# RWKV chunk matmuls re-placed over the four 64×64 PE quarters: score layout, block transposes, inverse reload and state chain

A Trainium2 kernel in Tile, reviewed for correctness before it was run.

## The reference

~~~python
import jax, jax.numpy as jnp
from jax import lax
import numpy as np
D_MODEL = 4096
BATCH = 1
SEQ = 256
DEPTH = 1
D_MIX = D_MODEL
RWKV_W = D_MIX // 2
CONV_W = D_MIX - RWKV_W
HEAD_SIZE = 64
N_HEADS = RWKV_W // HEAD_SIZE
LORA_W = 96
LORA_A = 96
CONV_K = 31
NORM_EPS = 1e-6
LN_EPS = 1e-5
GN_EPS = 1e-5 * HEAD_SIZE
SHIFT_COLS = 3 * RWKV_W + LORA_W + LORA_A
IN_COLS = SHIFT_COLS + RWKV_W + 2 * CONV_W + CONV_W
kernel_name = "hybrid_rwkv7_conformer_parallel"
def rms_norm(x, g):
    xf = x.astype(jnp.float32)
    y = xf * lax.rsqrt(jnp.mean(xf * xf, axis=-1, keepdims=True) + NORM_EPS)
    return (y * g.astype(jnp.float32)).astype(x.dtype)
def layer_norm(x, g, b):
    xf = x.astype(jnp.float32)
    mu = jnp.mean(xf, axis=-1, keepdims=True)
    var = jnp.mean(jnp.square(xf - mu), axis=-1, keepdims=True)
    y = (xf - mu) * lax.rsqrt(var + LN_EPS)
    return (y * g.astype(jnp.float32) + b.astype(jnp.float32)).astype(x.dtype)
def rwkv7_recurrence(r, w, k, v, kk, a):
    B, T, H, N = r.shape
    tm = lambda z: jnp.moveaxis(z, 1, 0)
    seq = (tm(r), tm(w), tm(k), tm(v), tm(kk), tm(kk * a))
    def step(S, inp):
        r_t, w_t, k_t, v_t, kk_t, b_t = inp
        sa = jnp.einsum('bhij,bhj->bhi', S, -kk_t)
        S = S * w_t[:, :, None, :] + sa[..., None] * b_t[:, :, None, :] + v_t[..., None] * k_t[:, :, None, :]
        y_t = jnp.einsum('bhij,bhj->bhi', S, r_t)
        return S, y_t
    S0 = jnp.zeros((B, H, N, N), jnp.float32)
    _, ys = lax.scan(step, S0, seq)
    return jnp.moveaxis(ys, 0, 1)
def setup_inputs(seed: int = 0) -> dict:
    key = jax.random.key(seed)
    ks = jax.random.split(key, 24)
    f32 = jnp.float32
    nrm = lambda k, s, sc: jax.random.normal(k, s, f32) * sc
    return {
        "x": nrm(ks[0], (BATCH, SEQ, D_MODEL), 1.0),
        "norm_pre_g": 1.0 + nrm(ks[1], (D_MODEL,), 0.02),
        "w_in": nrm(ks[2], (D_MODEL, IN_COLS), D_MODEL ** -0.5),
        "mu_shift": jax.random.uniform(ks[3], (SHIFT_COLS,), f32, 0.0, 1.0),
        "w0": jax.random.uniform(ks[4], (RWKV_W,), f32, -5.5, -0.5),
        "w_lora_up": nrm(ks[5], (LORA_W, RWKV_W), 0.5 * LORA_W ** -0.5),
        "a0": nrm(ks[6], (RWKV_W,), 0.1),
        "a_lora_up": nrm(ks[7], (LORA_A, RWKV_W), 0.5 * LORA_A ** -0.5),
        "k_k": 0.85 + nrm(ks[8], (RWKV_W,), 0.02),
        "k_a": 1.0 + nrm(ks[9], (RWKV_W,), 0.02),
        "r_k": nrm(ks[10], (N_HEADS, HEAD_SIZE), 0.1),
        "lnx_g": 1.0 + nrm(ks[11], (RWKV_W,), 0.02),
        "lnx_b": nrm(ks[12], (RWKV_W,), 0.01),
        "conv_w": nrm(ks[13], (CONV_K, CONV_W), CONV_K ** -0.5),
        "conv_b": nrm(ks[14], (CONV_W,), 0.01),
        "cln_g": 1.0 + nrm(ks[15], (CONV_W,), 0.02),
        "cln_b": nrm(ks[16], (CONV_W,), 0.01),
        "w_pw2": nrm(ks[17], (CONV_W, CONV_W), CONV_W ** -0.5),
        "b_pw2": nrm(ks[18], (CONV_W,), 0.01),
        "w_out": nrm(ks[19], (D_MIX, D_MODEL), D_MIX ** -0.5),
        "norm_post_g": 1.0 + nrm(ks[20], (D_MODEL,), 0.02),
    }
def hybrid_layer(x, norm_pre_g, w_in, mu_shift, w0, w_lora_up, a0, a_lora_up, k_k, k_a, r_k,
                 lnx_g, lnx_b, conv_w, conv_b, cln_g, cln_b, w_pw2, b_pw2, w_out, norm_post_g):
    B, T, _ = x.shape
    f32 = jnp.float32
    h = rms_norm(x, norm_pre_g)
    proj = jnp.einsum('btd,dc->btc', h, w_in)
    c0 = SHIFT_COLS
    c1 = c0 + RWKV_W
    c2 = c1 + CONV_W
    c3 = c2 + CONV_W
    rwkv_in, g_rwkv, glu_v, glu_g, g_conv = jnp.split(proj, [c0, c1, c2, c3], axis=-1)
    prev = jnp.pad(rwkv_in, ((0, 0), (1, 0), (0, 0)))[:, :-1]
    xs = rwkv_in + (prev - rwkv_in) * mu_shift
    r, k, v, w_low, a_low = jnp.split(xs, [RWKV_W, 2 * RWKV_W, 3 * RWKV_W, 3 * RWKV_W + LORA_W], axis=-1)
    w_log = -jax.nn.softplus(-(w0 + jnp.tanh(w_low) @ w_lora_up).astype(f32)) - 0.5
    decay = jnp.exp(-jnp.exp(w_log))
    a = jax.nn.sigmoid((a0 + a_low @ a_lora_up).astype(f32))
    hs = lambda z: z.astype(f32).reshape(B, T, N_HEADS, HEAD_SIZE)
    r_h, k_f, v_h, a_h, w_h = hs(r), hs(k), hs(v), hs(a), hs(decay)
    k_k_h = k_k.astype(f32).reshape(N_HEADS, HEAD_SIZE)
    k_a_h = k_a.astype(f32).reshape(N_HEADS, HEAD_SIZE)
    kk = k_f * k_k_h
    kk = kk / jnp.maximum(jnp.linalg.norm(kk, axis=-1, keepdims=True), 1e-12)
    k_h = k_f * (1.0 + (a_h - 1.0) * k_a_h)
    y = rwkv7_recurrence(r_h, w_h, k_h, v_h, kk, a_h)
    mu = jnp.mean(y, axis=-1, keepdims=True)
    var = jnp.mean(jnp.square(y - mu), axis=-1, keepdims=True)
    y = ((y - mu) * lax.rsqrt(var + GN_EPS)).reshape(B, T, RWKV_W)
    y = y * lnx_g.astype(f32) + lnx_b.astype(f32)
    bonus = jnp.sum(r_h * k_h * r_k.astype(f32), axis=-1, keepdims=True) * v_h
    y = (y + bonus.reshape(B, T, RWKV_W)).astype(x.dtype)
    y_rwkv = y * jax.nn.silu(g_rwkv)
    u = glu_v * jax.nn.sigmoid(glu_g)
    u_pad = jnp.pad(u, ((0, 0), (CONV_K - 1, 0), (0, 0)))
    c = lax.conv_general_dilated(u_pad, conv_w[:, None, :].astype(u.dtype), window_strides=(1,),
                                 padding='VALID', dimension_numbers=('NWC', 'WIO', 'NWC'),
                                 feature_group_count=CONV_W) + conv_b
    c = jax.nn.silu(layer_norm(c, cln_g, cln_b))
    c = jnp.einsum('btc,ce->bte', c, w_pw2) + b_pw2
    y_conv = c * jax.nn.silu(g_conv)
    mix = jnp.concatenate([y_rwkv, y_conv], axis=-1)
    out = jnp.einsum('btc,cd->btd', mix, w_out)
    return x + rms_norm(out, norm_post_g)
def reference(x, norm_pre_g, w_in, mu_shift, w0, w_lora_up, a0, a_lora_up, k_k, k_a, r_k,
              lnx_g, lnx_b, conv_w, conv_b, cln_g, cln_b, w_pw2, b_pw2, w_out, norm_post_g):
    for _ in range(DEPTH):
        x = hybrid_layer(x, norm_pre_g, w_in, mu_shift, w0, w_lora_up, a0, a_lora_up, k_k, k_a, r_k,
                         lnx_g, lnx_b, conv_w, conv_b, cln_g, cln_b, w_pw2, b_pw2, w_out, norm_post_g)
    return x
_first_inputs = setup_inputs
def setup_inputs(seed=0):
    import zlib
    import numpy as np
    out = dict(_first_inputs(seed))
    spreads = {}
    factors = {'w_lora_up': 3.366,
     'k_k': 6.77,
     'k_a': 3.873,
     'lnx_g': 4.916,
     'lnx_b': 8.0,
     'conv_b': 7.293,
     'cln_g': 6.324,
     'cln_b': 8.0,
     'b_pw2': 8.0,
     'norm_post_g': 3.997}
    for name, (base, spread) in spreads.items():
        noise = np.random.default_rng([zlib.crc32(name.encode()), seed]).standard_normal(out[name].shape)
        drawn = base * np.exp(spread * noise) if base else spread * noise
        out[name] = __import__('jax').numpy.asarray(drawn.astype(out[name].dtype))
    for name, factor in factors.items():
        out[name] = (out[name] * factor).astype(out[name].dtype)
    return out
_narrow_inputs = setup_inputs
def setup_inputs(seed=0):
    out = dict(_narrow_inputs(seed))
    wider = {'k_k': 6.96,
     'lnx_g': 4.58,
     'lnx_b': 5.54,
     'cln_g': 4.64,
     'cln_b': 7.91,
     'b_pw2': 5.46,
     'norm_post_g': 3.27}
    for name, times in wider.items():
        mean = out[name].mean()
        out[name] = (mean + times * (out[name] - mean)).astype(out[name].dtype)
    return out
_drawn_inputs = setup_inputs
def setup_inputs(seed=0):
    import zlib
    import numpy as np
    out = dict(_drawn_inputs(seed))
    spreads = {}
    factors = {}
    for name, (base, spread) in spreads.items():
        noise = np.random.default_rng([zlib.crc32(name.encode()), seed]).standard_normal(out[name].shape)
        drawn = base * np.exp(spread * noise) if base else spread * noise
        out[name] = __import__('jax').numpy.asarray(drawn.astype(out[name].dtype))
    for name, factor in factors.items():
        out[name] = (out[name] * factor).astype(out[name].dtype)
    return out
~~~

## The kernel before

This version passed the check below.

Parts that the change does not touch are left out, as marked.

~~~python
from contextlib import ExitStack
import numpy as np
import concourse.bass as bass
import concourse.tile as tile
from concourse import mybir
from concourse._compat import with_exitstack
F32 = mybir.dt.float32
F32R = mybir.dt.float32r
AF = mybir.ActivationFunctionType
ALU = mybir.AluOpType
AX = mybir.AxisListType
PSUM = bass.MemoryType.PSUM
DRAM = bass.MemoryType.DRAM
P = 128
T = 256
D = 4096
W = 2048
NK = D // P
LORA = 96
CK = 31
CH = 32
NCH = T // CH
BN = 512
KC = 2
COL = dict(r=0, k=2048, v=4096, low=6144, g=6336, gv=8384, gg=10432, gc=12480)
PT = 2
RL0 = (BN + 2 * LORA) // 2
WARM = 9
SLACK = 0.0
CREDIT = 1500.0
HI_LEAD, LO_LEAD = 4, 3
MANUAL = {mybir.EngineType.PE, mybir.EngineType.DVE, mybir.EngineType.Activation}
DECAY = float(np.exp(-0.5))
PV = {}
# ... lines 35 to 40 left out
PV_N = _o
CS = {}
_o = 0
for _n, _w in (("ident", 128), ("mask", 128), ("mean", 128), ("rst", NCH * (CH + 1)),
               ("bones", 128), ("eye", 16 * CH)):
    CS[_n] = (_o, _o + _w)
    _o += _w
CS_N = _o
def constants():
    c = np.zeros((P, CS_N), np.float32)
    p = np.arange(P)
    a, b = CS["ident"]
    c[:, a:b] = np.eye(P)
    a, b = CS["mask"]
    s = (p % CH)[:, None]
    j = np.arange(CH)[None, :]
    c[:, a:b] = np.concatenate([j >= s, j > s, j > s, j >= s], axis=1)
    a, b = CS["bones"]
    c[:, a:b] = (p[:, None] // 64) == (p[None, :] // 64)
    a, b = CS["mean"]
    c[:, a:b] = 1.0 / W
    a, b = CS["rst"]
    c[:, a:b] = (np.arange(NCH * (CH + 1)) % (CH + 1) != 0)[None, :]
    a, b = CS["eye"]
    l = np.arange(16)[None, :, None] % 8
    k = np.arange(CH)[None, None, :]
    c[:, a:b] = (k == 4 * l + (p // 32)[:, None, None]).reshape(P, 16 * CH)
    return c
class Meter:
# ... lines 70 to 84 left out
def dve_cost(name, args, kw):
    n = _free(kw["in_"] if "in_" in kw else (kw["out"] if "out" in kw else args[0]))
    if name == "reciprocal":
        return 6.3 * n + 70
# ... lines 89 to 92 left out
    return 1.04 * n + 70
_table = [None]
def act_cost(name, args, kw):
    t = kw["func"]
    ns = 0.0
    if t not in (AF.Copy, AF.Identity, AF.Square) and t != _table[0]:
        _table[0] = t
        ns = 1290.0
    ap = sum(not isinstance(kw.get(k, 1.0), float) for k in ("scale", "bias"))
    return 0.84 * _free(kw["out"]) + 90 + 93 * ap + ns
def pe_cost(name, args, kw):
# ... lines 104 to 106 left out
    if args[1].dtype == F32R:
        return 0.417 * n + 3.0
    return max(1.69 * n, 80.0) if args[1].shape[0] == P else 45.0
class Side:
    def __init__(self, meters, turn):
# ... lines 112 to 126 left out
    def step(self):
        self.turn()
        pe = self.meters[-1].ns
        for i, m in enumerate(self.meters[:-1]):
            self.base[i] = max(self.base[i], pe - m.ns - CREDIT)
        room = lambda: all(m.ns + b < pe + SLACK for m, b in zip(self.meters[:-1], self.base))
        lanes = sorted(self.lanes)
        while lanes and room():
            lanes = [l for l in lanes if room() and self.one(l) == 0]
    def drain(self, cond):
        while cond():
            self.turn()
            if all([self.one(l) == "wait" for l in sorted(self.lanes)]):
                assert not cond()
    def busy(self):
        return any(self.lanes.values())
@with_exitstack
def hybrid(ctx: ExitStack, tc, a, out):
# ... lines 145 to 147 left out
    vec = Meter(nc.vector, dve_cost)
    pe = Meter(nc.tensor, pe_cost)
    one = ctx.enter_context(tc.tile_pool(name="one", bufs=1))
    wp = ctx.enter_context(tc.tile_pool(name="wp", bufs=3))
    xp = ctx.enter_context(tc.tile_pool(name="xp", bufs=1))
    cvp = ctx.enter_context(tc.tile_pool(name="cvp", bufs=1))
    ptp = ctx.enter_context(tc.tile_pool(name="ptp", bufs=2))
    dr = ctx.enter_context(tc.tile_pool(name="dr", bufs=1, space=DRAM))
    ps_acc = ctx.enter_context(tc.tile_pool(name="ps_acc", bufs=4, space=PSUM))
    ps_tp = ctx.enter_context(tc.tile_pool(name="ps_tp", bufs=2, space=PSUM))
    ps_ch = ctx.enter_context(tc.tile_pool(name="ps_ch", bufs=1, space=PSUM))
    c_dr = dr.tile([4, P, 2, 512], F32, name="c_dr")
    y_dr = dr.tile([8, P, 512], F32, name="y_dr")
    sgc_dr = dr.tile([4, P, 1024], F32, name="sgc_dr")
    n_dr = dr.tile([8, 4, 8, CH, CH], F32, name="n_dr")
    x_dr = dr.tile([8, 4, 8, CH, CH], F32, name="x_dr")
    cst = one.tile([P, CS["bones"][0]], F32, name="cst")
    pv = one.tile([P, PV_N], F32, name="pv")
    mlow = one.tile([LORA, 2], F32, name="mlow")
# ... lines 167 to 170 left out
    omu = one.tile([P, 48], F32, name="omu")
    oka = one.tile([P, 16], F32, name="oka")
    omlow = one.tile([LORA, 2], F32, name="omlow")
    eps = one.tile([P, 3], F32, name="eps")
    rstd = one.tile([P, 2], F32, name="rstd")
    lowh = one.tile([LORA, 2, T], F32R, name="lowh")
    lowl = one.tile([LORA, 2, T], F32R, name="lowl")
    bones = one.tile([P, P], F32R, name="bones")
    ident = cs("ident")
    def load_params():
        nc.sync.dma_start(out=cst, in_=a["cst"][:, 0:CS["bones"][0]])
        rw["bones"] = rw["pool"].tile([P, P], F32, name="c_sq", bufs=1)
# ... lines 183 to 185 left out
    def derive_params():
        hi_of(bones, rw["bones"])
        mu0, mu1 = PV["mu"]
        vec.tensor_scalar(out=omu, in0=pv[:, mu0:mu1], scalar1=-1.0, scalar2=1.0, op0=ALU.mult, op1=ALU.add)
        k0, k1 = PV["k_a"]
        vec.tensor_scalar(out=oka, in0=pv[:, k0:k1], scalar1=-1.0, scalar2=1.0, op0=ALU.mult, op1=ALU.add)
        vec.tensor_scalar(out=omlow, in0=mlow, scalar1=-1.0, scalar2=1.0, op0=ALU.mult, op1=ALU.add)
    def turn():
        tpn[0] -= tpf[0]
        tpf[0] = 0
    side = Side((vec, sca, pe), turn)
    st = {}
    rw = {}
# ... lines 199 to 201 left out
    def tp_get(shape):
        tpn[0] += 1
        return ps_tp.tile(shape, F32, name="tp")
# ... lines 205 to 207 left out
    def pt_get(shape):
        ptn[0] += 1
        return ptp.tile(shape, F32, name="pt")
# ... lines 211 to 215 left out
    def tp_wait():
        while tpn[0] >= 2:
            yield "wait"
    def hi_of(hi, src):
        act(out=hi, in_=src, func=AF.Copy)
    def lo_of(lo, src, hi):
        vec.tensor_tensor(out=lo, in0=src, in1=hi.bitcast(F32), op=ALU.subtract)
    xT_v = a["xT"].rearrange("(kt p) t -> p kt t", p=P)
    xk_v = a["x"].rearrange("(tt p) d -> p tt d", p=P)
    XTAG = ["c_ar", "c_q", "c_bkt", "c_uv"]
    def x_load(i):
        if i % 2 == 0:
            st["xc"] = rw["pool"].tile([P, 8, T + 1], F32, name=XTAG[i // 2], bufs=1)
        t = st["xc"][:, 4 * (i % 2):4 * (i % 2) + 4, :]
        if i == 0:
            for k0, k1 in ((0, 1), (1, 2), (2, 4)):
                nc.sync.dma_start(out=t[:, k0:k1, :], in_=xT_v[:, k0:k1, :])
                if k0 < KC:
                    load(0, k0)
        else:
            nc.sync.dma_start(out=t, in_=xT_v[:, 4 * i:4 * i + 4, :])
        st["xr", i] = t
# ... lines 238 to 242 left out
    def x_sq(i):
        xr = st["xr", i][:, :, 0:T]
        if i == 0:
            st["sa"] = rw["pool"].tile([P, 4, T], F32, name="c_y", bufs=1)
            nc.gpsimd.tensor_tensor(out=st["sa"], in0=xr, in1=xr, op=ALU.mult)
        else:
            q = rw["pool"].tile([P, 4, T], F32, name="t_bk", bufs=1)
            nc.gpsimd.tensor_tensor(out=q, in0=xr, in1=xr, op=ALU.mult)
            nc.gpsimd.tensor_tensor(out=st["sa"], in0=st["sa"], in1=q, op=ALU.add)
    def job_rstd():
        yield from tp_wait()
        s = tp_get([P, 2, 2])
        for tt in range(2):
            for j in range(4):
                pe.matmul(s[:, tt, :], st["sa"][:, j, tt * P:(tt + 1) * P], cs("mean")[:, 0:2], start=(j == 0), stop=(j == 3))
        yield
        s1 = one.tile([P, 2], F32, name="s1")
# ... lines 260 to 262 left out
        vec.reciprocal(out=rstd, in_=s1)
        st["rstd"] = True
        yield
    def job_low(pl):
        lowT = rw["pool"].tile([LORA, 2, T], F32, name="t_0", bufs=1)
        yield from tp_wait()
        tp = tp_get([P, 2, T])
        for i in range(2):
            for tt in range(2):
                pe.transpose(tp[0:LORA, i, tt * P:(tt + 1) * P], pl[:, tt, i * LORA:(i + 1) * LORA], ident)
        yield
        for i in range(2):
# ... lines 275 to 287 left out
        yield
        rw["low"] = True
    MUO = dict(r=0, k=16, v=32)
    def transposes(tp, src, half):
        for q in range(2):
            for tt in range(2):
                c0 = (half * 2 + q) * P
                pe.transpose(tp[:, q, tt * P:(tt + 1) * P], src[:, tt, c0:c0 + P], ident)
    def job_shift(kind, g, pt):
        rp = rw["pool"]
        for half in range(2):
            u = 2 * g + half
            while u >= 2 and not rw.get(("prepd", u - 2)):
                yield "wait"
            dst = rp.tile([P, 2 * T], F32, name="s_" + kind, bufs=2)
            dv = dst.rearrange("p (q t) -> p q t", q=2)
            yield from tp_wait()
            tp = tp_get([P, 2, T])
# ... lines 306 to 315 left out
            yield
            rw[(kind, u)] = dst
            if half:
                pt_put()
    HS = [slice(0, 64), slice(64, 128)]
    BS = [slice(0, 32), slice(64, 96)]
    KS = [slice(32, 64), slice(96, 128)]
    VR = (BS, KS)
    UR = (KS, BS)
    DIAG = ((0, 0), (1, 1), (1, 0), (0, 1))
    C1 = CH + 1
    def e2(x):
        return x.rearrange("p (g e) t -> p g e t", e=2)
    def c3(x):
        return x[:, 0:512].rearrange("p (c t) -> p c t", t=CH)
    def head_sums(src, tag):
        rp = rw["pool"]
        hi = rp.tile([P, 512], F32R, name="t_1", bufs=1)
        hi_of(hi, src)
        yield
        lo = rp.tile([P, 512], F32R, name=tag, bufs=1)
        lo_of(lo, src, hi)
        yield
        yield
        yield from tp_wait()
        sums = tp_get([P, 512])
        pe.matmul(sums, bones, hi, start=True, stop=False)
        pe.matmul(sums, bones, lo, start=False, stop=True)
        yield
        return sums
    def job_prep(u):
        rp = rw["pool"]
        lw = rp.tile([LORA, 2, T], F32, name="t_bk", bufs=1)
        nc.gpsimd.dma_start(out=lw[:, 0, :], in_=a["w_lora_up"][:, u * T:(u + 1) * T])
        nc.gpsimd.dma_start(out=lw[:, 1, :], in_=a["a_lora_up"][:, u * T:(u + 1) * T])
        for _ in range(4):
            yield
        while "low" not in rw:
            yield "wait"
        lwh = rp.tile([LORA, 2, T], F32R, name="t_0", bufs=1)
        lwl = rp.tile([LORA, 2, T], F32R, name="t_1", bufs=1)
# ... lines 357 to 360 left out
        sw = rp.tile([P, 16, C1], F32, name="t_sw", bufs=1)
        vec.memset(sw[:, :, 0:1], 0.0)
        av = rp.tile([P, 512], F32, name="t_a", bufs=1)
        for i in range(2):
            yield from tp_wait()
            z = tp_get([P, 2, T])
            for q in range(2):
                qc = slice(q * P, (q + 1) * P)
                pe.matmul(z[:, q, :], lwh[:, i, qc], lowh[:, i, :], start=True, stop=False)
                pe.matmul(z[:, q, :], lwh[:, i, qc], lowl[:, i, :], start=False, stop=False)
                pe.matmul(z[:, q, :], lwl[:, i, qc], lowh[:, i, :], start=False, stop=True)
            yield
            for q in range(2):
                if i == 0:
                    act(out=sw[:, q * 8:(q + 1) * 8, 1:C1], in_=z[:, q, :].rearrange("p (c t) -> p c t", t=CH),
                        func=AF.Sigmoid, bias=par("w0", u * 2 + q))
                else:
                    act(out=av[:, q * T:(q + 1) * T], in_=z[:, q, :], func=AF.Sigmoid, bias=par("a0", u * 2 + q))
            tp_put()
        yield
        pi_ = rp.tile([P, 16, C1], F32, name="t_pi", bufs=1)
        for q in range(2):
# ... lines 383 to 386 left out
            yield 0
        while not all((k, u) in rw for k in "krv"):
            yield "wait"
        ks, rs, vs = (rw[(k, u)] for k in "krv")
        ksv = ks.rearrange("p (q t) -> p q t", q=2)
        rsv = rs.rearrange("p (q t) -> p q t", q=2)
        t0 = rp.tile([P, 512], F32, name="t_0", bufs=1)
# ... lines 394 to 397 left out
        pt_ = rp.tile([P, 16, C1], F32, name="t_sw", bufs=1)
# ... lines 399 to 402 left out
        t1 = rp.tile([P, 512], F32, name="t_1", bufs=1)
        act(out=t1, in_=sp, func=AF.Sqrt)
        tp_put()
        yield
        vec.tensor_scalar(out=t1, in0=t1, scalar1=1e-12, scalar2=None, op0=ALU.max)
        for q in range(4):
            vec.reciprocal(out=t1[:, q * P:(q + 1) * P], in_=t1[:, q * P:(q + 1) * P])
            yield 0
        kkn = rp.tile([P, 512], F32, name="t_0", bufs=1)
        for q in range(2):
            vec.scalar_tensor_tensor(out=kkn[:, q * T:(q + 1) * T], in0=ksv[:, q, :], scalar=par("k_k", u * 2 + q),
                                     in1=t1[:, q * T:(q + 1) * T], op0=ALU.mult, op1=ALU.mult)
            yield 0
        pr, un = u // 2, u % 2
        if un == 0:
            while pr and not rw.get(("chained", pr - 1)):
                yield "wait"
            rw["pair", pr] = dict(ar=rp.tile([P, 2, 16, 64], F32, name="c_ar", bufs=1),
                                  qs=rp.tile([P, 2, 2, NCH, 64], F32, name="c_q", bufs=1),
                                  bkt=rp.tile([P, 2, NCH, 2, 64], F32, name="c_bkt", bufs=1),
                                  uv=rp.tile([P, 2, NCH, 2, 64], F32, name="c_uv", bufs=1),
                                  pc=one.tile([P, 2, 16], F32, name="c_pc"))
        pair = rw["pair", pr]
        ar, qs, bkt, uv, pc = (pair[k][:, un] for k in ("ar", "qs", "bkt", "uv", "pc"))
        bk = rp.tile([P, NCH, 2, 64], F32, name="t_bk", bufs=1)
        ar4 = ar.rearrange("p (g e) (x t) -> p g (e x) t", e=2, x=2)
        bk8 = bk.rearrange("p (g e) q (x t) -> p g (e q x) t", e=2, x=2)
        vec.tensor_tensor(out=ar4[:, :, 1:3], in0=e2(c3(kkn)), in1=e2(pt_[:, :, 0:CH]), op=ALU.mult)
        yield 0
        kh = rp.tile([P, 512], F32, name="t_1", bufs=1)
# ... lines 433 to 442 left out
        yield
        vec.tensor_tensor(out=kh, in0=kh, in1=ks, op=ALU.mult)
        yield 0
        for q in range(2):
            qc = slice(q * 8, q * 8 + 8)
            vec.tensor_tensor(out=bk8[:, :, 2 * q:2 * q + 6:5], in0=e2(c3(kh)[:, qc]), in1=e2(pi_[:, qc, 1:C1]), op=ALU.mult)
        yield 0
        vec.tensor_copy(out=pc, in_=pt_[:, :, CH])
        yield
        bq = rp.tile([P, 512], F32, name="t_0", bufs=1)
        while tpn[0] > 0:
            yield "wait"
        qp = [tp_get([P, NCH, 64]) for _ in range(2)]
        for c in range(NCH):
            for q, h in DIAG:
                pe.matmul(qp[h][HS[q], c, :], bk[HS[h], c, q, :], ar[HS[h], q * 8 + c, :], start=True, stop=True)
            if c % 4 == 3:
                for q in range(2 if c == 3 else 0):
                    vec.scalar_tensor_tensor(out=bq[:, q * T:(q + 1) * T], in0=rsv[:, q, :], scalar=par("r_k", u * 2 + q),
                                             in1=kh[:, q * T:(q + 1) * T], op0=ALU.mult, op1=ALU.mult)
                yield
        for h in range(2):
            vec.tensor_tensor(out=e2(qs[:, h]), in0=e2(qp[h]),
                              in1=cs("mask").rearrange("p (e j) -> p e j", e=2).unsqueeze(1).broadcast_to([P, 4, 2, 64]), op=ALU.mult)
            tp_put()
            yield 0
        for y in range(4):
            x = y % 2
            nc.gpsimd.dma_start(out=n_dr[u, y].rearrange("(h g) k j -> k h g j", h=2),
                                in_=qs[y * CH:(y + 1) * CH, :, 1 - x::2, x * CH:(x + 1) * CH])
        rw[("n", u)] = True
        bp = yield from head_sums(bq, "t_sw")
        if un == 0:
            while pr and not rw.get(("done", pr - 1)):
                yield "wait"
            pair["bv"] = rp.tile([P, 2, 512], F32, name="c_bv", bufs=1)
        vec.tensor_tensor(out=pair["bv"][:, un], in0=bp, in1=vs[:, 0:512], op=ALU.mult)
        tp_put()
        yield
        for b in range(2):
            yield from tp_wait()
            t = tp_get([P, 4, P])
            for i in range(4):
                pe.transpose(t[:, i, :], bk[:, 4 * b + i].rearrange("p q x -> p (q x)"), ident)
            yield
            act(out=bkt[:, 4 * b:4 * b + 4], in_=t.rearrange("p c (h x) -> p c h x", h=2), func=AF.Copy)
            tp_put()
        for q in range(2):
            act(out=bk[:, 0:4, q, :].rearrange("p g (e t) -> p g e t", e=2), in_=e2(c3(vs)[:, q * 8:q * 8 + 8]), func=AF.Copy)
        yield
        yield from tp_wait()
        t = tp_get([P, 4, P])
        for i in range(4):
            pe.transpose(t[:, i, :], bk[:, i].rearrange("p q x -> p (q x)"), ident)
        yield
        for e in range(2):
            act(out=uv[:, e::2], in_=t.rearrange("p c (h x) -> p c h x", h=2), func=AF.Copy)
        tp_put()
        rw[("prepd", u)] = True
        yield
    def job_inv(pr):
        rp = rw["pool"]
        while ("n", 2 * pr + 1) not in rw or (pr and not rw.get(("done", pr - 1))):
            yield "wait"
        xi = rp.tile([P, 2, 8, CH], F32, name="t_x", bufs=1)
        nc.gpsimd.dma_start(out=xi.rearrange("p n l k -> p (n l k)"), in_=a["cst"][:, CS["eye"][0]:CS["eye"][1]])
        yield
        yield
        nt = rp.tile([P, 2, CH, CH], F32, name="c_y", bufs=1)
        for rho in range(4):
            nc.gpsimd.dma_start(out=nt[rho * 32:(rho + 1) * 32].rearrange("p n k j -> p n (k j)"),
                                in_=n_dr[2 * pr:2 * pr + 2].rearrange("n y g k j -> (y g) n (k j)"))
        for _ in range(6):
            yield
        vec.memset(nt.rearrange("p n k j -> p n (k j)")[:, :, 0:CH * CH:CH + 1], -1.0)
        yield 0
        for j in range(1, CH):
            l = (j + 3) // 4 if j % 4 == 0 else j // 4 + 1
            tm = rp.tile([P, 2, 8, CH], F32, name="c_sq", bufs=1)
            vec.tensor_tensor(out=tm[:, :, 0:l, 0:j + 1], in0=xi[:, :, 0:l, 0:j + 1],
                              in1=nt[:, :, 0:j + 1, j].unsqueeze(2).broadcast_to([P, 2, l, j + 1]), op=ALU.mult)
            yield 0
            vec.tensor_reduce(out=xi[:, :, 0:l, j], in_=tm[:, :, 0:l, 0:j + 1], axis=AX.X, op=ALU.add, negate=True)
            yield 0
        yield
        xv = x_dr[2 * pr:2 * pr + 2].rearrange("n y g (l r) j -> r (y g) n l j", r=4)
        for rho in range(4):
            for un in range(2):
                nc.gpsimd.dma_start(out=xv[rho][:, un], in_=xi[rho * 32:(rho + 1) * 32, un])
        xt = rp.tile([P, 2, 8, CH], F32, name="c_x", bufs=1)
        for y in range(4):
            for un in range(2):
                nc.gpsimd.dma_start(out=xt[y * CH:(y + 1) * CH, un], in_=x_dr[2 * pr + un, y].rearrange("g i j -> i g j"))
        for _ in range(15):
            yield
        rw["pair", pr]["xt"] = xt
    def job_chain(pr):
        rp = rw["pool"]
        while ("prepd", 2 * pr + 1) not in rw or "xt" not in rw["pair", pr]:
            yield "wait"
        d = rw.pop(("pair", pr))
        ar, qs, bkt, uv, pc, bv, xt = (d[k] for k in ("ar", "qs", "bkt", "uv", "pc", "bv", "xt"))
        ys = rp.tile([P, 4, 2, 2, 64], F32, name="c_y", bufs=1)
        S = pz = ry = None
        RY, RU, RO, RD = (slice(i * 64, i * 64 + 64) for i in range(4))
        PAR = ((0, 0), (1, 0), (0, 1), (1, 1))
        UN = range(2)
        def swap(x):
            return x.rearrange("p b n x -> p n b x")
        def outputs(c):
            for rows in (slice(0, P),) if c % 2 == 0 else KS:
                vec.tensor_tensor(out=ys[rows, c // 2], in0=swap(pz[rows, :, :, RO]), in1=ry[rows], op=ALU.add)
        for c in range(NCH):
            vr, ur = VR[c % 2], UR[c % 2]
            if c > 0:
                outputs(c - 1)
                Sn = rp.tile([P, 2, 2, 64], F32, name="c_s", bufs=2)
                dec = pc[:, :, c - 1::8].unsqueeze(3).broadcast_to([P, 2, 2, 64])
                if S is None:
                    vec.tensor_tensor(out=Sn, in0=swap(pz[:, :, :, RD]), in1=dec, op=ALU.mult)
                else:
                    vec.tensor_tensor(out=Sn, in0=swap(pz[:, :, :, RD]), in1=S, op=ALU.add)
                    vec.tensor_tensor(out=Sn, in0=Sn, in1=dec, op=ALU.mult)
                S = Sn
                yield
            pz = ps_ch.tile([P, 2, 2, 256], F32, name="pz")
            for n in UN:
                for q, h in PAR:
                    pe.matmul(pz[HS[q], h, n, RY], qs[vr[q], n, h, c, :], uv[vr[q], n, c, h, :], start=True, stop=S is None)
                for q, h in DIAG if S is not None else ():
                    pe.matmul(pz[HS[q], h, n, RY], ar[HS[h], n, q * 8 + c, :], S[HS[h], n, q, :], start=False, stop=True)
            yield
            ry = rp.tile([P, 2, 2, 64], F32, name="c_ry", bufs=1)
            act(out=ry, in_=swap(pz[:, :, :, RY]), func=AF.Copy)
            for n in UN:
                for q, h in PAR:
                    pe.matmul(pz[ur[q], h, n, RU], xt[ur[q], n, h * 4 + c // 2, :], ry[ur[q], n, h, :], start=True, stop=True)
            yield
            act(out=uv[ur[0], :, c], in_=swap(pz[ur[0], :, :, RU]), func=AF.Copy, scale=-1.0)
            vec.tensor_scalar(out=uv[ur[1], :, c], in0=swap(pz[ur[1], :, :, RU]), scalar1=-1.0, scalar2=None, op0=ALU.mult)
            for n in UN if c < NCH - 1 else ():
                for q, h in DIAG:
                    pe.matmul(pz[HS[h], q, n, RD], bkt[HS[q], n, c, h, :], uv[HS[q], n, c, h, :], start=True, stop=True)
            for n in UN:
                for q, h in PAR:
                    ro, k0 = (KS, CH) if c % 2 else (HS, 0)
                    pe.matmul(pz[ro[q], h, n, RO], qs[ur[q], n, h, c, k0:], uv[ur[q], n, c, h, :], start=True, stop=True)
            yield
        outputs(NCH - 1)
        rw[("chained", pr)] = True
        yield 0
        mv = rp.tile([P, 2, 16], F32, name="c_mv", bufs=1)
        mn, vr = mv[:, 0], mv[:, 1]
        y3 = ys.rearrange("p c n h x -> p (c n h) x")
        for b in range(2):
            sl = slice(b * 8, b * 8 + 8)
            vec.tensor_reduce(out=mn[:, sl], in_=y3[:, sl, :], axis=AX.X, op=ALU.add)
            yield 0
        vec.tensor_scalar(out=mn, in0=mn, scalar1=1.0 / 64, scalar2=None, op0=ALU.mult)
        for b in range(2):
            sl = slice(b * 8, b * 8 + 8)
            yb = y3[:, sl, :]
# ... lines 605 to 607 left out
            sq = rp.tile([P, 8, 64], F32, name="c_sq", bufs=1)
            act(out=sq, in_=yb, func=AF.Square)
            yield
            vec.tensor_reduce(out=vr[:, sl], in_=sq, axis=AX.X, op=ALU.add)
            yield 0
        yield
        act(out=vr, in_=vr, func=AF.Sqrt, scale=1.0 / 64, bias=eps[:, 2:3])
        yield
        yield
        vec.reciprocal(out=vr, in_=vr)
        for b in range(2):
            sl = slice(b * 8, b * 8 + 8)
            yb = y3[:, sl, :]
            vec.tensor_tensor(out=yb, in0=yb, in1=vr[:, sl].unsqueeze(2).broadcast_to([P, 8, 64]), op=ALU.mult)
            yield 0
        yield
        for n in UN:
            u = 2 * pr + n
            yo = rp.tile([P, 16, CH], F32, name="c_sq", bufs=1)
            bv3 = bv[:, n].rearrange("p (c t) -> p c t", t=CH)
            yield from tp_wait()
            t = tp_get([P, 4, P])
            for i in range(4):
                pe.transpose(t[:, i, :], ys[:, i, n].rearrange("p h x -> p (h x)"), ident)
            yield
            for q in range(2):
# ... lines 634 to 637 left out
            tp_put()
            nc.gpsimd.dma_start(out=y_dr[u], in_=yo.rearrange("p c t -> p (c t)"))
            if n == 0:
                for _ in range(6):
                    yield
        rw[("done", pr)] = True
        yield
    def job_conv(j, u):
        for half in range(2):
# ... lines 647 to 653 left out
            for q in range(2):
                up = cvp.tile([P, CK - 1 + T], F32, name="up", bufs=3)
# ... lines 656 to 661 left out
            c = cvp.tile([P, 2, T], F32, name="cw", bufs=2)
# ... lines 663 to 667 left out
            for k in range(1, CK):
                for q in range(2):
# ... lines 670 to 672 left out
                    yield 0
            nc.gpsimd.dma_start(out=c_dr[j, :, half], in_=c.rearrange("p q t -> p (q t)"))
    def job_ln():
        yield from open_conv()
        cp = cv["pool"]
        c = cp.tile([P, 16, T], F32, name="c_c")
        for b in range(4):
            nc.gpsimd.dma_start(out=c[:, 4 * b:4 * b + 4, :].rearrange("p c t -> p (c t)"), in_=c_dr[b].rearrange("p h x -> p (h x)"))
        for _ in range(6):
            yield
        s = cp.tile([P, T], F32, name="ln_s", bufs=1)
        s4 = cp.tile([P, 4, T], F32, name="ln_t", bufs=2)
# ... lines 685 to 691 left out
        m = tp_get([P, T])
        pe.matmul(m, cs("mean"), s, start=True, stop=True)
        yield
        for b in range(4):
# ... lines 696 to 700 left out
        s4 = cp.tile([P, 4, T], F32, name="ln_t", bufs=2)
        for b in range(4):
            sq = cp.tile([P, 4, T], F32, name="ln_q", bufs=1)
# ... lines 704 to 706 left out
            yield
        cv["sq"] = True
        vec.tensor_reduce(out=s, in_=s4.rearrange("p c t -> p t c"), axis=AX.X, op=ALU.add)
        for _ in range(3):
            yield
        yield from tp_wait()
        m = tp_get([P, T])
        pe.matmul(m, cs("mean"), s, start=True, stop=True)
        yield
        r = cp.tile([P, T], F32, name="ln_r", bufs=1)
# ... lines 717 to 723 left out
        chl = cp.tile([P, 2, 16, T], F32R, name="chl", bufs=1)
# ... lines 725 to 740 left out
    def job_gate(j, sg):
        yield from open_conv()
        cp = cv["pool"]
        if j == 0:
            cv["m"] = cp.tile([P, 16, T], F32, name="c_m")
            cv["mix"] = set()
        m = cv["m"]
        while "sq" not in cv:
            yield "wait"
        yl = cp.tile([P, 2, 2, T], F32, name="ln_q", bufs=1)
        for i in range(2):
            nc.gpsimd.dma_start(out=yl[:, i].rearrange("p q t -> p (q t)"), in_=y_dr[2 * j + i])
        for _ in range(4):
            yield
# ... lines 755 to 767 left out
    def job_mixr():
        st["mh"] = xp.tile([P, NK, T], F32R, name="lh")
        st["ml"] = xp.tile([P, NK, T], F32R, name="ll")
# ... lines 771 to 821 left out
    def ev_gc(j):
        def f(acc):
            yield from pt_wait()
            sg = pt_get([P, 2, BN])
            for tt in range(2):
                act(out=sg[:, tt, :], in_=acc[tt], func=AF.Silu, scale=rstd[:, tt:tt + 1])
                yield
            nc.gpsimd.dma_start(out=sgc_dr[j], in_=sg.rearrange("p a b -> p (a b)"))
            pt_put()
        return f
    def open_conv():
        while not rw.get(("done", 3)):
            yield "wait"
        if "pool" not in cv:
            for _ in range(5):
                yield
        if "pool" not in cv:
            rw["ctx"].close()
            cv["pool"] = ctx.enter_context(tc.tile_pool(name="cp", bufs=1))
# ... lines 841 to 871 left out
    def pre_pw(j):
        cp = cv["pool"]
        sg = cp.tile([P, 2, BN], F32, name="ln_t", bufs=2)
        nc.gpsimd.dma_start(out=sg.rearrange("p a b -> p (a b)"), in_=sgc_dr[j])
        bb = cp.tile([P, BN], F32, name="bb", bufs=2)
        nc.gpsimd.dma_start(out=bb, in_=a["b_pw2"][0:1, j * BN:(j + 1) * BN].broadcast_to([P, BN]))
        cv["pw", j] = (sg, bb)
    def ev_pw(j):
# ... lines 880 to 889 left out
    NB = D // BN
    ss2 = one.tile([P, 2, NB], F32, name="ss2")
    def pre_out(j):
        cp = cv["pool"]
        gb = cp.tile([P, BN], F32, name="bb", bufs=2)
        nc.gpsimd.dma_start(out=gb, in_=a["norm_post_g"][0:1, j * BN:(j + 1) * BN].broadcast_to([P, BN]))
        cv["go", j] = gb
    def out_tile(j, acc, tt, mid=None):
        gb = cv["go", j]
        junk = tp_get([P, BN])
# ... lines 900 to 904 left out
    def ev_out(j):
        def f(acc):
            if j == 0:
                cv["o"] = cv["pool"].tile([P, 2, D], F32, name="chl", bufs=1)
            if j == NB - 2:
                cv["xr"] = []
                for q in range(2):
                    t = cv["pool"].tile([P, D], F32, name="c_c" if q else "c_m")
                    nc.gpsimd.dma_start(out=t, in_=xk_v[:, q, :])
                    cv["xr"].append(t)
            for tt in range(2):
# ... lines 916 to 921 left out
    def finish(tt, acc):
        s2 = one.tile([P, 1], F32, name="s2")
        r2 = one.tile([P, 1], F32, name="r2")
# ... lines 925 to 936 left out
    blocks = []
    def add(w, cols, nk, lhs, ev, pre=None):
        blocks.append(dict(w=w, cols=cols, n=sum(n for _, n in cols), nk=nk, lhs=lhs, ev=ev, pre=pre))
    X = lambda: (st["lh"], st["ll"])
    CHL = lambda: (st["ch"][:, 0], st["ch"][:, 1])
    MX = lambda: (st["mh"], st["ml"])
    win = a["w_in"]
    for g in range(4):
        for kind in "krv":
            if g == 0 and kind == "r":
                add(win, [(COL["r"], RL0)], NK, X, ev_r0)
                add(win, [(COL["r"] + RL0, BN - RL0), (COL["low"], 2 * LORA)], NK, X, ev_low)
            else:
                add(win, [(COL[kind] + g * BN, BN)], NK, X, ev_shift(kind, g))
        add(win, [(COL["gg"] + g * BN, BN)], NK, X, ev_gg(g))
# ... lines 952 to 962 left out
    for bi, b in enumerate(blocks):
        for k0 in range(0, b["nk"], KC):
            for kk in range(KC):
                slots.append((bi, k0 + kk, len(chunks), kk))
            chunks.append((bi, k0))
    st["lh"] = xp.tile([P, NK, T], F32R, name="lh")
    st["ll"] = xp.tile([P, NK, T], F32R, name="ll")
    st["warm"] = one.tile([P, 1], F32, name="warm")
    rw["ctx"] = ExitStack()
    rw["pool"] = rw["ctx"].enter_context(tc.tile_pool(name="rp", bufs=1))
    raws, his, los = {}, {}, {}
    def load(i, kk=None):
        if i >= len(chunks):
            return
        bi, k0 = chunks[i]
        b = blocks[bi]
        t = raws[i] if kk else wp.tile([P, KC, b["n"]], F32, name="wr", bufs=4)
        src = b["w"].rearrange("(kt p) c -> p kt c", p=P)[:, k0:k0 + KC]
        if kk is not None:
            nc.sync.dma_start(out=t[:, kk, :], in_=src[:, kk, b["cols"][0][0]:sum(b["cols"][0])])
        else:
            o = 0
            for c, n in b["cols"]:
                nc.sync.dma_start(out=t[:, :, o:o + n], in_=src[:, :, c:c + n])
                o += n
        raws[i] = t
    def w_hi(s):
# ... lines 990 to 994 left out
        if bi == len(blocks) - 1 and k in KEEP:
            pool, tag, n = KEEP[k]
            t = (cv["pool"] if pool else ptp).tile([P, 2, BN], F32R, name=tag, bufs=n)
            his[s], los[s] = t[:, 0], t[:, 1]
        else:
            his[s] = wp.tile([P, blocks[bi]["n"]], F32R, name="wh", bufs=5)
        hi_of(his[s], raws[i][:, kk, :])
    def w_lo(s):
# ... lines 1003 to 1007 left out
        if s not in los:
            los[s] = wp.tile([P, blocks[bi]["n"]], F32R, name="wl", bufs=5)
        lo_of(los[s], raws[i][:, kk, :], his[s])
    def mm(acc, tt, b, k, hi, lo, start, stop):
        lh, ll = b["lhs"]()
        ts = slice(tt * P, (tt + 1) * P)
        pe.matmul(acc[tt], lh[:, k, ts], hi, start=start, stop=False)
        pe.matmul(acc[tt], lh[:, k, ts], lo, start=False, stop=False)
        pe.matmul(acc[tt], ll[:, k, ts], hi, start=False, stop=stop)
    HOLD = 22
    KEEP = {22: (1, "ln_t", 2), 23: (1, "ln_t", 2), 24: (1, "ln_q", 1), 25: (0, "pt", 2), 26: (0, "pt", 2)}
    held = []
    HL, LL, RL = HI_LEAD, LO_LEAD, 5
    with tc.manual_schedule(engines=MANUAL):
        x_load(0)
        load(1)
        warm = ptp.tile([P, 512], mybir.dt.bfloat16, name="pt")
# ... lines 1025 to 1029 left out
        junk = ps_tp.tile([P, 512], F32, name="tp")
        for i in range(WARM):
            nc.tensor.matmul(junk, warm[:, 0:P], warm, start=True, stop=True)
        x_load(1)
        load(2)
# ... lines 1035 to 1041 left out
        x_sq(0)
        acc = None
        evict = None
        for s, (bi, k, i, kk) in enumerate(slots):
            b = blocks[bi]
            st["slot"] = s
            if kk == 0 and i + RL < len(chunks):
                if s < 28 and s % 4 == 0:
                    x_load(s // 4 + 3) if s // 4 + 3 < 8 else None
                load(i + RL)
            if bi == 0 and k % 4 == 2 and k > 2:
# ... lines 1053 to 1057 left out
            if k == 0:
                if b["pre"]:
                    b["pre"]()
                acc = [ps_acc.tile([P, b["n"]], F32, name="acc") for _ in range(2)]
            if b["lhs"] is CHL:
                side.drain(lambda: cv.get("chk", 0) <= k)
            if b["lhs"] is MX:
                side.drain(lambda: k not in cv["mix"])
            last = bi == len(blocks) - 1
            for tt in range(2):
                if last and tt == 1 and k >= HOLD:
                    held.append((k, his[s], los[s]))
                else:
                    mm(acc, tt, b, k, his[s], los[s], k == 0, k == b["nk"] - 1)
            del his[s], los[s]
# ... lines 1073 to 1094 left out
def kernel(**inputs):
# ... lines 1096 to 1100 left out
    for n, v in arrays.items():
        aps[n] = nc.dram_tensor("in_" + n, v.shape, mybir.dt.from_np(v.dtype), kind="ExternalInput").ap()
    out = nc.dram_tensor("out_0", (T, D), F32, kind="ExternalOutput").ap()
# ... lines 1104 to 1122 left out
~~~

## The change

Each head (q, h) of a unit now keeps its chunk scores, its k/b rows and its v/u rows in partition half q^h instead of half q. The RY, RU and RO matmuls of the recurrence therefore spread over all four 64×64 quarters of the PE array instead of only the two diagonal ones. A helper of four 64×64 identity matmuls replaces the full transposes, and the inverse matrices are reloaded per h into half q, where the right-hand side lies. The score-times-v matmuls of both units are also issued before any matmul that needs the state S.

~~~diff
--- before.py
+++ after.py
@@ -327,8 +327,11 @@
     def e2(x):
         return x.rearrange("p (g e) t -> p g e t", e=2)
     def c3(x):
         return x[:, 0:512].rearrange("p (c t) -> p c t", t=CH)
+    def turn_over(dst, src):
+        for q, h in DIAG:
+            pe.matmul(dst[HS[q ^ h], h * 64:h * 64 + 64], src[HS[h], q, :], ident[HS[h], HS[h]], start=True, stop=True)
     def head_sums(src, tag):
         rp = rw["pool"]
         hi = rp.tile([P, 512], F32R, name="t_1", bufs=1)
         hi_of(hi, src)
@@ -454,9 +457,9 @@
             yield "wait"
         qp = [tp_get([P, NCH, 64]) for _ in range(2)]
         for c in range(NCH):
             for q, h in DIAG:
-                pe.matmul(qp[h][HS[q], c, :], bk[HS[h], c, q, :], ar[HS[h], q * 8 + c, :], start=True, stop=True)
+                pe.matmul(qp[h][HS[q ^ h], c, :], bk[HS[h], c, q, :], ar[HS[h], q * 8 + c, :], start=True, stop=True)
             if c % 4 == 3:
                 for q in range(2 if c == 3 else 0):
                     vec.scalar_tensor_tensor(out=bq[:, q * T:(q + 1) * T], in0=rsv[:, q, :], scalar=par("r_k", u * 2 + q),
                                              in1=kh[:, q * T:(q + 1) * T], op0=ALU.mult, op1=ALU.mult)
@@ -482,9 +485,9 @@
         for b in range(2):
             yield from tp_wait()
             t = tp_get([P, 4, P])
             for i in range(4):
-                pe.transpose(t[:, i, :], bk[:, 4 * b + i].rearrange("p q x -> p (q x)"), ident)
+                turn_over(t[:, i, :], bk[:, 4 * b + i])
             yield
             act(out=bkt[:, 4 * b:4 * b + 4], in_=t.rearrange("p c (h x) -> p c h x", h=2), func=AF.Copy)
             tp_put()
         for q in range(2):
@@ -492,9 +495,9 @@
         yield
         yield from tp_wait()
         t = tp_get([P, 4, P])
         for i in range(4):
-            pe.transpose(t[:, i, :], bk[:, i].rearrange("p q x -> p (q x)"), ident)
+            turn_over(t[:, i, :], bk[:, i])
         yield
         for e in range(2):
             act(out=uv[:, e::2], in_=t.rearrange("p c (h x) -> p c h x", h=2), func=AF.Copy)
         tp_put()
@@ -531,9 +534,11 @@
                 nc.gpsimd.dma_start(out=xv[rho][:, un], in_=xi[rho * 32:(rho + 1) * 32, un])
         xt = rp.tile([P, 2, 8, CH], F32, name="c_x", bufs=1)
         for y in range(4):
             for un in range(2):
-                nc.gpsimd.dma_start(out=xt[y * CH:(y + 1) * CH, un], in_=x_dr[2 * pr + un, y].rearrange("g i j -> i g j"))
+                for h in range(2):
+                    nc.gpsimd.dma_start(out=xt[y * CH:(y + 1) * CH, un, h * 4:h * 4 + 4],
+                                        in_=x_dr[2 * pr + un, y ^ (2 * h), h * 4:h * 4 + 4].rearrange("g i j -> i g j"))
         for _ in range(15):
             yield
         rw["pair", pr]["xt"] = xt
     def job_chain(pr):
@@ -544,9 +549,8 @@
         ar, qs, bkt, uv, pc, bv, xt = (d[k] for k in ("ar", "qs", "bkt", "uv", "pc", "bv", "xt"))
         ys = rp.tile([P, 4, 2, 2, 64], F32, name="c_y", bufs=1)
         S = pz = ry = None
         RY, RU, RO, RD = (slice(i * 64, i * 64 + 64) for i in range(4))
-        PAR = ((0, 0), (1, 0), (0, 1), (1, 1))
         UN = range(2)
         def swap(x):
             return x.rearrange("p b n x -> p n b x")
         def outputs(c):
@@ -566,28 +570,29 @@
                 S = Sn
                 yield
             pz = ps_ch.tile([P, 2, 2, 256], F32, name="pz")
             for n in UN:
-                for q, h in PAR:
-                    pe.matmul(pz[HS[q], h, n, RY], qs[vr[q], n, h, c, :], uv[vr[q], n, c, h, :], start=True, stop=S is None)
-                for q, h in DIAG if S is not None else ():
+                for q, h in DIAG:
+                    pe.matmul(pz[HS[q], h, n, RY], qs[vr[q ^ h], n, h, c, :], uv[vr[q ^ h], n, c, h, :], start=n == 0, stop=S is None)
+            for n in UN if S is not None else ():
+                for q, h in DIAG:
                     pe.matmul(pz[HS[q], h, n, RY], ar[HS[h], n, q * 8 + c, :], S[HS[h], n, q, :], start=False, stop=True)
             yield
             ry = rp.tile([P, 2, 2, 64], F32, name="c_ry", bufs=1)
             act(out=ry, in_=swap(pz[:, :, :, RY]), func=AF.Copy)
             for n in UN:
-                for q, h in PAR:
-                    pe.matmul(pz[ur[q], h, n, RU], xt[ur[q], n, h * 4 + c // 2, :], ry[ur[q], n, h, :], start=True, stop=True)
+                for q, h in DIAG:
+                    pe.matmul(pz[ur[q ^ h], h, n, RU], xt[ur[q], n, h * 4 + c // 2, :], ry[ur[q], n, h, :], start=True, stop=True)
             yield
             act(out=uv[ur[0], :, c], in_=swap(pz[ur[0], :, :, RU]), func=AF.Copy, scale=-1.0)
             vec.tensor_scalar(out=uv[ur[1], :, c], in0=swap(pz[ur[1], :, :, RU]), scalar1=-1.0, scalar2=None, op0=ALU.mult)
             for n in UN if c < NCH - 1 else ():
                 for q, h in DIAG:
-                    pe.matmul(pz[HS[h], q, n, RD], bkt[HS[q], n, c, h, :], uv[HS[q], n, c, h, :], start=True, stop=True)
+                    pe.matmul(pz[HS[h], q, n, RD], bkt[HS[q ^ h], n, c, h, :], uv[HS[q ^ h], n, c, h, :], start=True, stop=True)
             for n in UN:
-                for q, h in PAR:
+                for q, h in DIAG:
                     ro, k0 = (KS, CH) if c % 2 else (HS, 0)
-                    pe.matmul(pz[ro[q], h, n, RO], qs[ur[q], n, h, c, k0:], uv[ur[q], n, c, h, :], start=True, stop=True)
+                    pe.matmul(pz[ro[q], h, n, RO], qs[ur[q ^ h], n, h, c, k0:], uv[ur[q ^ h], n, c, h, :], start=True, stop=True)
             yield
         outputs(NCH - 1)
         rw[("chained", pr)] = True
         yield 0
~~~

## The check

The check is the build for the chip, then a run in the instruction-level simulator with its race detector on. The run must end, and the outputs must be finite and agree with the reference within bounds. The ways it can end:

A. it passes
B. a data race: two accesses to the same memory (SBUF, PSUM or DRAM) that nothing orders, a PSUM bank conflict among them
C. a semaphore race: a wait that different increments can meet, or an increment or clear that is not ordered with a wait and can change what the wait sees
D. deadlock or hang: instructions wait on each other for ever, whether the build finds the cycle, the simulator stops, or the run times out
E. NaN or inf turns up in an output or on the way
F. wrong values: finite, but they differ from the reference by more than the check allows
G. a read of memory that was never written or still holds another tile's data, or an access out of bounds
H. the build refuses the kernel: no space, an operand or instruction that the hardware rules do not allow, or a check of the builder such as low-precision accumulation
I. the chip stops the program with an error

## The review, before the run

**Layout, head by head.**
- `qp[h][HS[q ^ h], c, :]` puts head (q, h) in half q^h. For each h, q = 0, 1 covers both halves, so the mask multiply reads a full tile. The mask depends only on `p % CH`, so moving between halves does not change it.
- `turn_over` computes dst[m, n] = src[h*64+n, q, m]. Rows are the 64 columns of `bk`, in half q^h, and columns are h*64+x. Its four writes cover all of `t[:, i, :]`: half 0 gets (0,0) and (1,1), half 1 gets (1,0) and (0,1). So `bkt` and the v rows of `uv` lie in half q^h.
- `n_dr[u, y]` slot h*4+g now holds head q = (y//2)^h. The inversion works on each matrix separately. The reload from `y ^ (2 * h)` puts head q in half (y//2) = q, and the chunk parity y%2 is kept.
- RU contracts `xt[ur[q]]` with `ry[ur[q]]`. `ry` lies in half q because RY is written to `HS[q]`. RU lands in `ur[q ^ h]`, and the negated copies keep partitions, so u joins v in half q^h.
- RD contracts `bkt` and `uv` in `HS[q ^ h]` and still writes `pz[HS[h], q]`, as `S` expects. RO contracts `ur[q ^ h]` into `ro[q]`, the layout `outputs` and `ys` use.
- Each lhsT/rhs pair starts at the same partition. All three uses of `PAR` are gone from the code shown.

**Accumulation bits.** This is the riskiest numeric point. Bank h of `pz` holds both n, at columns 0 and 256. RY for n = 0 uses start=True, which clears the whole bank for the quadrants of `HS[q]`. RY for n = 1 uses start=False, finds clear bits and overwrites. The `ar` matmuls then add to both.

A start on n = 1 would have cleared n = 0's bits before its `ar` add; `start=n == 0` prevents that. This is an idiom the Trainium skill's PSUM page allows: groups with disjoint columns, first_mm only on the first. At c = 0 no add follows. RU, RD and RO use start=True after RY is complete and add nothing. In `turn_over` every matmul has start and stop set, and clearing bits leaves data intact.

**Ordering across engines.** RD (1,1) now needs only half 0 of `uv`, written by ACT, yet writes half 1 of bank 1. The DVE `tensor_scalar` may still be reading `pz[ur[1], :, :, RU]` there. Tile's same-bank tracking within `pz` makes the PE wait. `pz` has one buffer and `outputs(c - 1)` precedes the next tile, as before.

**Row tiles in one bank.** In RY, RU, RD and RO the row half equals bank^column half, so two row halves never meet in one bank and quadrant. `ar` breaks this only at a distance of four matmuls; it already broke it before.

`turn_over` breaks it at once: (0,0) and (1,1) come from row halves 0 and 1 into half 0 of the same bank. The skill's PSUM page says such concurrent writes raise a collision on silicon. The addresses are disjoint and the PE stream is in order, so a simulator race detector should see ordered writes. This place deserves the least trust, and a chip run should be made before relying on it.

**DMA.** There are now 16 reloads of `xt` per pair instead of 8. They write disjoint [32, 4, 32] blocks that cover the tile, and each reads DRAM tile bytes that the `xv` writes filled, so Tile orders them.

**Numerics.** The identity product is fp32 with zeros elsewhere. `pi_` is bounded by about exp(32·0.607) ≈ 2.7e8, so no 0·inf arises.

**Space, slots, scheduling.** PSUM stays at 4+2+2 banks. No pool tag or yield is added. Only PE cost estimates shift, and the job guards (`prepd`, `chained`, `done`) are unchanged.

Chances: A 74%, B 9%, C 1%, D 3%, E 1%, F 5%, G 3%, H 3%, I 1%.

Forecast: A.

## The result

The version failed with a data race.

~~~text
PsumBankConflict: PSUM bank conflict (core 0): PE WRITE(tp_2355) and the earlier PE WRITE(tp_2355) both use PSUM bank 5, partitions 0-31, and nothing orders them: the earlier instruction is PE instruction #1111 and engine PE is only synchronized with PE instructions through #1078. PSUM collision: two Tensor Engine matmuls from different row tiles (stationary operands at SBUF partitions 0 and 64, tiling mode 64x64) write the same PSUM bank quadrant (partitions 0-63 and 0-63) without ordering. The PE array runs different row tiles of one tiling mode concurrently; on trn2 this is NRT error 1004 (PSUM_COLLISION) at 4 or more fp32 columns per matmul and silently wrong sums at 1-2 columns. Order the two with a semaphore wait, or put them on different banks. (neuron-cc's scheduler fences such pairs, in a pass concourse does not run; Tile serializes the accesses to each PSUM bank.)
Prior Instruction I-2356 :  PE Matmult out=[dt.float32@tp_2355_set:[[512, 64], [1, 64]]] in=[dt.float32@cst_86_set:[[648, 64], [1, 64]], dt.float32@t_bk_2131_set:[[1024, 64], [1, 64]]] start_tensor_calc=True stop_tensor_calc=True tile_size=(64, 64) tile_position=(0, 0) 
Current Instruction I-2357 :  PE Matmult out=[dt.float32@tp_2355_set+64:[[512, 64], [1, 64]]] in=[dt.float32@cst_86_set+41536:[[648, 64], [1, 64]], dt.float32@t_bk_2131_set+65600:[[1024, 64], [1, 64]]] start_tensor_calc=True stop_tensor_calc=True tile_size=(64, 64) tile_position=(64, 0) 
~~~

## The repair

A later version passed the same check. Against the failing version:

~~~diff
--- before.py
+++ after.py
@@ -322,21 +322,27 @@
     KS = [slice(32, 64), slice(96, 128)]
     VR = (BS, KS)
     UR = (KS, BS)
     DIAG = ((0, 0), (1, 1), (1, 0), (0, 1))
     C1 = CH + 1
     def e2(x):
         return x.rearrange("p (g e) t -> p g e t", e=2)
     def c3(x):
         return x[:, 0:512].rearrange("p (c t) -> p c t", t=CH)
-    def turn_over(dst, src):
-        for q, h in DIAG:
-            pe.matmul(dst[HS[q ^ h], h * 64:h * 64 + 64], src[HS[h], q, :], ident[HS[h], HS[h]], start=True, stop=True)
+    def turned(src, n):
+        while tpn[0] > 0:
+            yield "wait"
+        t = [tp_get([P, n, 64]) for _ in range(2)]
+        for i in range(n):
+            for q, h in DIAG:
+                pe.matmul(t[h][HS[q ^ h], i, :], src[HS[h], i, q, :], ident[HS[h], HS[h]], start=True, stop=True)
+        yield
+        return t
     def head_sums(src, tag):
         rp = rw["pool"]
         hi = rp.tile([P, 512], F32R, name="t_1", bufs=1)
         hi_of(hi, src)
         yield
         lo = rp.tile([P, 512], F32R, name=tag, bufs=1)
         lo_of(lo, src, hi)
         yield
         yield
@@ -476,37 +482,30 @@
         rw[("n", u)] = True
         bp = yield from head_sums(bq, "t_sw")
         if un == 0:
             while pr and not rw.get(("done", pr - 1)):
                 yield "wait"
             pair["bv"] = rp.tile([P, 2, 512], F32, name="c_bv", bufs=1)
         vec.tensor_tensor(out=pair["bv"][:, un], in0=bp, in1=vs[:, 0:512], op=ALU.mult)
         tp_put()
         yield
-        for b in range(2):
-            yield from tp_wait()
-            t = tp_get([P, 4, P])
-            for i in range(4):
-                turn_over(t[:, i, :], bk[:, 4 * b + i])
-            yield
-            act(out=bkt[:, 4 * b:4 * b + 4], in_=t.rearrange("p c (h x) -> p c h x", h=2), func=AF.Copy)
+        t = yield from turned(bk, NCH)
+        for h in range(2):
+            act(out=bkt[:, :, h], in_=t[h], func=AF.Copy)
             tp_put()
         for q in range(2):
             act(out=bk[:, 0:4, q, :].rearrange("p g (e t) -> p g e t", e=2), in_=e2(c3(vs)[:, q * 8:q * 8 + 8]), func=AF.Copy)
         yield
-        yield from tp_wait()
-        t = tp_get([P, 4, P])
-        for i in range(4):
-            turn_over(t[:, i, :], bk[:, i])
-        yield
-        for e in range(2):
-            act(out=uv[:, e::2], in_=t.rearrange("p c (h x) -> p c h x", h=2), func=AF.Copy)
-        tp_put()
+        t = yield from turned(bk, NCH // 2)
+        for h in range(2):
+            for e in range(2):
+                act(out=uv[:, e::2, h], in_=t[h], func=AF.Copy)
+            tp_put()
         rw[("prepd", u)] = True
         yield
     def job_inv(pr):
         rp = rw["pool"]
         while ("n", 2 * pr + 1) not in rw or (pr and not rw.get(("done", pr - 1))):
             yield "wait"
         xi = rp.tile([P, 2, 8, CH], F32, name="t_x", bufs=1)
         nc.gpsimd.dma_start(out=xi.rearrange("p n l k -> p (n l k)"), in_=a["cst"][:, CS["eye"][0]:CS["eye"][1]])
         yield
@@ -566,22 +565,22 @@
                     vec.tensor_tensor(out=Sn, in0=swap(pz[:, :, :, RD]), in1=dec, op=ALU.mult)
                 else:
                     vec.tensor_tensor(out=Sn, in0=swap(pz[:, :, :, RD]), in1=S, op=ALU.add)
                     vec.tensor_tensor(out=Sn, in0=Sn, in1=dec, op=ALU.mult)
                 S = Sn
                 yield
             pz = ps_ch.tile([P, 2, 2, 256], F32, name="pz")
             for n in UN:
                 for q, h in DIAG:
-                    pe.matmul(pz[HS[q], h, n, RY], qs[vr[q ^ h], n, h, c, :], uv[vr[q ^ h], n, c, h, :], start=n == 0, stop=S is None)
+                    pe.matmul(pz[HS[q], h, n, RY], qs[vr[q ^ h], n, h, c, :], uv[vr[q ^ h], n, c, h, :], start=n == 0, stop=S is None and n == 1)
             for n in UN if S is not None else ():
                 for q, h in DIAG:
-                    pe.matmul(pz[HS[q], h, n, RY], ar[HS[h], n, q * 8 + c, :], S[HS[h], n, q, :], start=False, stop=True)
+                    pe.matmul(pz[HS[q], h, n, RY], ar[HS[h], n, q * 8 + c, :], S[HS[h], n, q, :], start=False, stop=n == 1)
             yield
             ry = rp.tile([P, 2, 2, 64], F32, name="c_ry", bufs=1)
             act(out=ry, in_=swap(pz[:, :, :, RY]), func=AF.Copy)
             for n in UN:
                 for q, h in DIAG:
                     pe.matmul(pz[ur[q ^ h], h, n, RU], xt[ur[q], n, h * 4 + c // 2, :], ry[ur[q], n, h, :], start=True, stop=True)
             yield
             act(out=uv[ur[0], :, c], in_=swap(pz[ur[0], :, :, RU]), func=AF.Copy, scale=-1.0)
             vec.tensor_scalar(out=uv[ur[1], :, c], in0=swap(pz[ur[1], :, :, RU]), scalar1=-1.0, scalar2=None, op0=ALU.mult)
~~~

## Which parts matter

Each of these was run through the same check:

- only the part of the repair at lines 575 to 578 (from `pe.matmul(pz[HS[q], h, n, RY], qs[vr[q ^ h], n, h, c, :], uv[vr[q ^ h]`) of the failing version: failed with a data race, as before

## Why

**The fault.** It is in `turn_over`:

`pe.matmul(dst[HS[q ^ h], h * 64:h * 64 + 64], src[HS[h], q, :], ident[HS[h], HS[h]], start=True, stop=True)`

The operands start at partition 64·h, so h picks the row tile. The output half is q^h. The bank is that of `dst`, the same for all four matmuls. With `DIAG = ((0, 0), (1, 1), (1, 0), (0, 1))` this gives:

| (q, h) | row tile | output partitions | columns in `dst` |
|---|---|---|---|
| (0, 0) | 0 | 0–63 | 0–63 |
| (1, 1) | 64 | 0–63 | 64–127 |
| (1, 0) | 0 | 64–127 | 0–63 |
| (0, 1) | 64 | 64–127 | 64–127 |

Neighbours in program order thus write one bank and one partition half from different row tiles. It happens twice per call. The columns are disjoint, but the conflict is counted by bank and quadrant.

**The message.** I-2356 has `tile_position=(0, 0)`, reads `t_bk` at offset 0 and writes column 0: this is (0, 0). I-2357 has `tile_position=(64, 0)` and writes `+64`. Its `t_bk` offset is 65600 = 64·1024 + 64, partition 64 and q = 1 of chunk 0. Its `cst` offset is 41536 = 64·648 + 64, which is `ident[64:, 64:]`. This is (1, 1) of the same call.

Chunk 0 at output column 0 fits two calls: i = 0 with b = 0 of the `bkt` loop, and i = 0 of the `uv` pass. The `bkt` loop comes first in the job and makes the same pair. The message does not name the unit.

PE was synchronized with itself only through #1078, and the earlier write is #1111, so no wait stands between the two. The message says the array runs different row tiles of one tiling mode concurrently, so the in-order stream does not count as order. The version before used one full 128-row `pe.transpose` per block, which has no row tiles.

**The repair.** `turned` takes two tiles, `t = [tp_get([P, n, 64]) for _ in range(2)]`, and writes `t[h][HS[q ^ h], i, :]`. PSUM tiles are padded to a bank, and n = 8 fills one exactly (8·64·4 = 2048 bytes). Row tile 0 therefore writes only bank `t[0]`, and row tile 64 only `t[1]`. The conflicting pair no longer exists, so this is a cure and not a silenced check. `qp` already followed the same scheme.

The rest of that part goes with it. `while tpn[0] > 0` waits until both slots are free, because two are taken at once. The copies into `bkt[:, :, h]` and `uv[:, e::2, h]` read one bank per h. A bank used again in the second call is first read out by those ACT copies.

**What does not cure it alone.** The changed `stop` flags on the RY and `ar` matmuls, run alone, failed with a data race as before.

**Not settled.** `turned` without the `stop` change was not run, so whether those flags answer some further complaint is open. The run of the failing version ended at this conflict, so it says nothing of the chain after it. The message ends with "Tile serializes the accesses to each PSUM bank", yet no wait was present here. PE is under `tc.manual_schedule(engines=MANUAL)`, but nothing shown proves that this is why.

## On a chip

Yes: the Trainium skill's PSUM page reports, from trn2 measurement, that two TensorE writes from different row tiles of one tiling mode into one bank and quadrant raise the collision error (status 1004) at four or more fp32 columns, and these matmuls write 64. The tool message says the same; this kernel was not run on a chip.

## The review in hindsight

The review found the place and the mechanism: "`turn_over` breaks it at once: (0,0) and (1,1) come from row halves 0 and 1 into half 0 of the same bank." It cited the hardware rule and named this the place of least trust, then forecast A with 9% on B.

The step that went wrong is "The addresses are disjoint and the PE stream is in order, so a simulator race detector should see ordered writes." It assumed without checking that the detector works by address and takes program order as proof that the two writes do not overlap in time. The rule it had just cited is by bank and quadrant and exists because row tiles overlap despite in-order issue. The check's own wording counts "a PSUM bank conflict" as a data race.

The code gave a second sign. `qp = [tp_get([P, NCH, 64]) for _ in range(2)]` spends two of the two `tp` slots so that each h has its own bank, and `pz` also puts h in a dimension that selects the bank for RY, RU and RO. The new helper was the place that put h in the columns of one bank.

## What to carry to other kernels

When a full-array matmul or transpose is split into smaller ones that start at different partitions, tabulate row tile, output bank and output quadrant for each. Two row tiles of one tiling mode must not meet in one bank and quadrant without a wait or an explicit drain; disjoint columns and program order do not excuse it. Giving each row tile its own bank removed the conflict here. A broken hardware rule found in a review should decide the forecast unless the checker is known to ignore it.
